# A change to a kernel

A Trainium2 kernel in raw Bass. Each change is traced through the code before it is run; then its result is given, and at the end why.

## The inputs

From the reference program:

~~~python
D_MODEL = 1024
BATCH = 1
SEQ = 1024
DEPTH = 2
N_EVEN = (DEPTH + 1) // 2
N_ODD = DEPTH // 2
DN_ALPHA = (2.0 * DEPTH) ** 0.25
DN_BETA = (8.0 * DEPTH) ** -0.25
RNN_WIDTH = D_MODEL // 2
RNN_HEADS = 8
RNN_HEAD_DIM = RNN_WIDTH // RNN_HEADS
CONV_WIDTH = 4
RG_C = 8.0
MLA_HEADS = 8
MLA_NOPE = 64
MLA_ROPE = 32
MLA_V = 64
MLA_Q_RANK = D_MODEL // 4
MLA_KV_RANK = D_MODEL // 8
MLA_WIDTH = MLA_HEADS * MLA_V
ROPE_THETA = 10000.0
Q_BLOCK = 128
AB_WIDTH = RNN_WIDTH + MLA_WIDTH
AB_IN = RNN_WIDTH + AB_WIDTH + MLA_Q_RANK + MLA_KV_RANK + MLA_ROPE
SSD_INNER = 2 * D_MODEL
SSD_HEAD_DIM = 64
SSD_HEADS = SSD_INNER // SSD_HEAD_DIM
SSD_GROUPS = 4
SSD_STATE = 128
SSD_CHUNK = 128
SSD_CONV_DIM = SSD_INNER + 2 * SSD_GROUPS * SSD_STATE
SSD_IN = SSD_INNER + SSD_CONV_DIM + SSD_HEADS
DEPTH_2 = 1
MIX_WIDTH = D_MODEL
ATTN_WIDTH = MIX_WIDTH // 2
SSM_WIDTH = MIX_WIDTH - ATTN_WIDTH
HEAD_DIM = 64
N_HEADS = ATTN_WIDTH // HEAD_DIM
BLOCK = 128
SSM_GROUP = 16
D_FF = 2816
def setup_inputs(seed=0):
    out = dict(first_inputs(seed))
    for name, value in second_inputs(seed + 1).items():
        if name != "x":
            out[name + "_2"] = value
    return out
def setup_inputs(seed=0):
    import zlib
    import numpy as np
    out = dict(_drawn_inputs(seed))
    spreads = {}
    factors = {'ab_conv_b': 2.693,
     'ab_gate_a_b': 8.0,
     'ab_gate_x_b': 8.0,
     'mla_q_norm': 8.0,
     'mla_kv_norm': 8.0,
     'ssd_conv_b': 4.148,
     'a_re_2': 200.0,
     'b_glu_2': 23.167,
     'ffn2_post_g_2': 3.542,
     'a_im_2': 33.296,
     'log_dt_2': 37.944,
     'b_re_2': 45.32,
     'b_im_2': 46.936,
     'c_re_2': 45.472,
     'c_im_2': 46.256}
    for name, (base, spread) in spreads.items():
        noise = np.random.default_rng([zlib.crc32(name.encode()), seed]).standard_normal(out[name].shape)
        drawn = base * np.exp(spread * noise) if base else spread * noise
        out[name] = __import__('jax').numpy.asarray(drawn.astype(out[name].dtype))
    for name, factor in factors.items():
        out[name] = (out[name] * factor).astype(out[name].dtype)
    return out
~~~

## The kernel

This version passes the check below. Parts that the changes do not touch are left out, as marked.

~~~python
from contextlib import ExitStack
import numpy as np
import concourse.bass as bass
from concourse import mybir
ACT = mybir.ActivationFunctionType
ALU = mybir.AluOpType
AX = mybir.AxisListType
F32 = mybir.dt.float32
F32R = mybir.dt.float32r
BF16 = mybir.dt.bfloat16
I32 = mybir.dt.int32
S = 1024
# ... lines 13 to 29 left out
class Queue:
# ... lines 31 to 52 left out
    def count(self):
        self.value, n = {}, 0
        for i, (_, signals) in enumerate(self.items):
# ... lines 56 to 83 left out
class Bank:
    def __init__(self, ap, index):
        self.ap = ap
        self.index = index
        self.free = []
# ... lines 89 to 92 left out
        self.free = free
# ... lines 94 to 96 left out
def flat(*tokens):
    out = []
    for t in tokens:
        if t is None:
            continue
        if isinstance(t, list):
            out += flat(*t)
        else:
            out.append(t)
    return out
def op(method):
    return lambda *a, **k: lambda e: method(e, *a, **k)
tt = op(lambda e, *a, **k: e.tensor_tensor(*a, **k))
# ... lines 110 to 155 left out
class Program:
    def __init__(self, nc, ctx, io, plan, kept):
# ... lines 158 to 163 left out
        self.PE, self.DV, self.AC, self.PO, self.SP, self.AD = (
            Queue(self.semaphore(n)) for n in ("pe", "dve", "act", "pool", "sp", "actdma"))
        ps = self.keep("ps", lambda: ctx.enter_context(nc.psum_tensor("ps", [128, 4096], F32)))
        self.ps = ps
        self.bank = [Bank(ps[:, 512 * i:512 * (i + 1)], i) for i in range(8)]
        self.page = [[] for _ in range(WORK_KB)]
        self.XH = self.at("XH", [128, 8, S], F32R, X_AT)
        self.XL = self.at("XL", [128, 8, S], F32R, X_AT + 32 * 1024)
        self.xready = [[[] for _ in range(8)] for _ in range(2)]
        self.xfree = [[[] for _ in range(8)] for _ in range(2)]
# ... lines 174 to 199 left out
    def take(self, name, shape, dt, kb):
        n = 1
        for s in shape[1:]:
            n *= s
        t = self.at(name, shape, dt, WORK_AT + kb * 1024)
        pages = range(kb, kb - (-n * (2 if dt == BF16 else 4) // 1024))
        assert pages[-1] < WORK_KB, (name, kb)
        free = []
        for p in pages:
            assert self.page[p] is not None, (name, p)
            free += [t for t in self.page[p] if t not in free]
            self.page[p] = None
        return Buf(t, pages, free)
# ... lines 213 to 218 left out
    def load(self):
        n = self.loaded
        s = n % NRAW
        name, _ = self.plan[n]
        free = self.split_done[n - NRAW] if n >= NRAW else None
        self.rawsem[s].dma(self.SP, self.raw[s][:, :, :].rearrange("p a b -> p (a b)"), self.io["units"][self.row[name]], free)
        self.loaded += 1
    def split(self, n):
# ... lines 227 to 230 left out
        free = self.unit_done[n - NSPLIT] if n >= NSPLIT else None
        if gain is None:
            th = self.AC(act(hi[:, :, :], raw[:, :, :], ACT.Copy), came, free)
            tl = self.DV(tt(lo[:, :, :], raw[:, :, :], hi[:, :, :].bitcast(F32), ALU.subtract), came, free, th)
        elif gain[1] == 1:
            g = self.col(gain[0])
            th = self.AC(act(hi[:, :, :], raw[:, :, :], ACT.Copy, scale=g), came, free, self.cols_ready)
            tl = self.DV(stt(lo[:, :, :], raw[:, :, :], g, hi[:, :, :].bitcast(F32), ALU.mult, ALU.subtract), came, free, th, self.cols_ready)
        elif gain[1] == 2:
            th, tl = [], []
            for k in range(2):
                g = self.col(gain[0] + k)
                half = slice(4 * k, 4 * (k + 1))
                th.append(self.AC(act(hi[:, half, :], raw[:, half, :], ACT.Copy, scale=g), came, free, self.cols_ready))
                tl = self.DV(stt(lo[:, half, :], raw[:, half, :], g, hi[:, half, :].bitcast(F32), ALU.mult, ALU.subtract), came, free, th[k], self.cols_ready)
            th = th[-1]
        else:
            ths = []
            for k in range(8):
                g = self.col(gain[0] + k)
                ths.append(self.AC(act(hi[:, k, :], raw[:, k, :], ACT.Copy, scale=g), came, free, self.cols_ready))
# ... lines 252 to 257 left out
    def pump(self):
        while len(self.units) < len(self.plan) and (len(self.units) < NSPLIT or len(self.unit_done) > len(self.units) - NSPLIT):
            while self.loaded < min(len(self.plan), len(self.units) + NRAW):
                self.load()
            self.split(len(self.units))
        while self.loaded < min(len(self.plan), len(self.units) + NRAW):
            self.load()
# ... lines 265 to 272 left out
    def done(self, token):
        self.unit_done.append(token)
# ... lines 275 to 282 left out
        PE = self.PE
        PE(mm(out, wh, xh, start=start, stop=False), *after)
        PE(mm(out, wh, xl, start=False, stop=False))
        return PE(mm(out, wl, xh, start=False, stop=stop))
# ... lines 287 to 319 left out
        io, DV, PO = self.io, self.DV, self.PO
# ... lines 321 to 326 left out
        t1 = DV(copy(self.mask_b[:, :], self.first_mask[:, :]), tm)
        t2 = DV(copy(self.ident_b[:, :], self.ident[:, :]), self.ident_ready)
# ... lines 329 to 356 left out
    def sum_state(self):
        return {"acc": self.acc_idle.pop(0), "n": 0, "ready": []}
# ... lines 359 to 361 left out
    def rstd(self, state, n, eps, bank, out, after_out, tok=None, after_tok=()):
        PE, DV, AC = self.PE, self.DV, self.AC
# ... lines 364 to 373 left out
        b.free = [t]
        t = DV(ts(y.bitcast(I32), v.bitcast(I32), -0.5, 1597463007.0, op0=ALU.mult, op1=ALU.add), t)
        for _ in range(3):
# ... lines 377 to 382 left out
        for _ in range(self.rate):
# ... lines 384 to 389 left out
        tc = AC(act(out, b.ap, ACT.Copy), tp, *after_out)
        b.free = [tc]
        return (tc, ttok) if tok is not None else tc
    def new_x(self, h, k, x, ready, square, bias=None):
        cut = slice(HALF * h, HALF * (h + 1))
        hi, lo = self.XH[:, k, cut], self.XL[:, k, cut]
        if bias is None:
            th = self.AC(act(hi, x, ACT.Copy), self.xfree[h][k], ready)
# ... lines 398 to 409 left out
        out, before = [], None
# ... lines 411 to 456 left out
    def tick(self, n=1):
        for _ in range(n * self.rate):
# ... lines 459 to 465 left out
    def layernorm(self, h, v, vready, total, g, b, bank, square, done):
        PE, DV, AC = self.PE, self.DV, self.AC
        rb = self.rb[h]
        ps = bank()
        tp = PE(mm(ps.ap, self.ones[:, :], self.acc[total["acc"]][:, :], start=True, stop=True), ps.free, total["ready"], self.ones_ready)
        self.sum_taken(total, tp)
        tm = AC(act(rb[:, :], ps.ap, ACT.Copy, scale=-1.0 / D), tp, self.rb_free[h])
        ps.free = [tm]
# ... lines 474 to 493 left out
        if sq:
            for _ in range(2 * self.rate):
# ... lines 496 to 506 left out
    def post_norm(self, h, y, ready, n, gain, bank, square, done, last=False):
        DV = self.DV
# ... lines 509 to 521 left out
        if last:
            out = []
            for k in range(8):
                a, t2, _ = tile(k)
# ... lines 526 to 531 left out
        if sq:
            for _ in range(2 * self.rate):
# ... lines 534 to 540 left out
    def project(self, unit, h, bank, M=128):
# ... lines 542 to 546 left out
    def half_tile(self, unit, h, bank, part, M=128):
# ... lines 548 to 553 left out
        DV, AC = self.DV, self.AC
# ... lines 555 to 579 left out
        t1 = DV(fill(csq[0:64, :], scale), csq.free)
# ... lines 581 to 585 left out
        DV = self.DV
# ... lines 587 to 596 left out
    def ab_columns(self):
        DV, AC = self.DV, self.AC
        d = self.dcols
        c, _ = self.columns["gate_a_b"]
        t = DV(ts(d[:, 0:8], self.cols[:, c:c + 8], 0.5, None, op0=ALU.mult), self.cols_ready)
        self.half_bias = [t]
        c, _ = self.columns["lam"]
        lam = self.cols[:, c:c + 4]
        neg, ex, z, z2, sp = d[:, 8:12], d[:, 12:16], d[:, 16:20], d[:, 20:24], d[:, 24:28]
        t1 = DV(ts(neg, lam, -1.0, None, op0=ALU.mult), self.cols_ready)
# ... lines 607 to 613 left out
    def ab_layer(self, square):
        PE, DV, AC, PO, SP, io = self.PE, self.DV, self.AC, self.PO, self.SP, self.io
# ... lines 616 to 631 left out
        for h in range(2):
# ... lines 633 to 635 left out
            tkv[h] = AC(act(ckv[:, cut], bank.ap, ACT.Copy), tp, ckv.free)
# ... lines 637 to 647 left out
        for h in range(2):
# ... lines 649 to 658 left out
            t5 = AC(act(krh[64:128, cut], s[64:128, :], ACT.Copy), t3, t4, krh.free)
# ... lines 660 to 670 left out
        for j in range(2):
            unit = self.unit(("ab", f"cq{j}"))
            for h in range(2):
# ... lines 674 to 676 left out
                tq[h][j] = AC(act(cq[:, j, cut], bank.ap, ACT.Copy), tp, cq.free)
# ... lines 678 to 697 left out
        for hd in range(8):
            qh, ql = out_[hd % 2]
            free = [(stage_sem[2 * (hd % 2)], stage_sem[2 * (hd % 2)].n), (stage_sem[2 * (hd % 2) + 1], stage_sem[2 * (hd % 2) + 1].n)] if hd >= 2 else flat(qh.free, ql.free, kr_saved if hd == 0 else None)
            parts = []
            for h in range(2):
                bank = self.next_bank(gemm)
                cut = slice(HALF * h, HALF * (h + 1))
                for j, u in enumerate((u0, u1)):
                    tp = self.mm3(bank.ap, u.hi[:, hd, :], u.lo[:, hd, :], cqh[:, j, cut], cql[:, j, cut], j == 0, j == 1,
# ... lines 707 to 710 left out
                t2 = AC(act(qh[:, cut], q[:, :], ACT.Copy), t1, free)
# ... lines 712 to 714 left out
            for j, b in enumerate((qh, ql)):
                saved.append(stage_sem[2 * (hd % 2) + j].dma(SP, io["s_q"][hd, j], b[:, :], parts))
# ... lines 717 to 724 left out
        for j in range(4):
# ... lines 726 to 728 left out
            for h in range(2):
# ... lines 730 to 732 left out
                t2 = AC(act(kh[:, cut], bank.ap, ACT.Copy), tp, free)
# ... lines 734 to 741 left out
        for i in range(8):
# ... lines 743 to 750 left out
            t2 = AC(act(v[:, :, 0:64], src, ACT.Copy), tp, free)
# ... lines 752 to 767 left out
    def latent(self, h, tiles, square, n, rb, ready):
# ... lines 769 to 771 left out
        for src, j, hi, lo in tiles:
# ... lines 773 to 776 left out
            t2 = self.AC(act(hh, s, ACT.Copy), t1, hi.free)
# ... lines 778 to 780 left out
    def rnn_in(self, i, xr, gemm):
        unit = self.unit(("ab", f"r{i}"))
        pad = self.PO(fill(xr[:, 0:3], 0.0), xr.free)
        out = [pad]
        for h in range(2):
            bank = self.next_bank(gemm)
            tp = self.project(unit, h, bank)
            t = self.AC(act(xr[:, 3 + HALF * h:3 + HALF * (h + 1)], bank.ap, ACT.Copy), tp, xr.free)
            bank.free = [t]
            out.append(t)
        self.done(tp)
        return out
    def rglru(self, xr, xr_ready, gemm):
        PE, DV, AC, SP = self.PE, self.DV, self.AC, self.SP
        d = self.dcols
        gates = self.ring(4, 5, 6)
        gh, gl = self.take("gth", [128, 8, 128], F32R, 77), self.take("gtl", [128, 8, 128], F32R, 81)
        unit = self.unit(("gates", 0))
        t = DV(copy(gh[:, :, :], unit.hi[:, :, :].bitcast(F32)), unit.ready, gh.free)
        t = tg = DV(copy(gl[:, :, :], unit.lo[:, :, :].bitcast(F32)), unit.ready, gl.free)
        self.done(t)
        gens = []
        for g in range(2):
            b = {n: self.take(f"{n}{g}", [128, S], F32R if n in ("xch", "xcl") else F32, 18 + 28 * g + 4 * i)
                 for i, n in enumerate(("xc", "xch", "xcl", "ta", "ti", "a", "z"))}
            b["y_sem"] = self.dmasem(f"yr{g}")
            gens.append(b)
        saved = []
        conv = [None] * 4
        free = [None, None]
        for i in range(4):
            b, x = gens[i % 2], xr[i % 2]
            xc, xch, xcl, ta, ti, a, z = (b[n] for n in ("xc", "xch", "xcl", "ta", "ti", "a", "z"))
            if i < 2:
                old = flat(*[b[n].free for n in ("xc", "xch", "xcl", "ta", "ti", "a", "z")])
            else:
                old = flat(free[i % 2])
            t = DV(ts(xc[:, :], x[:, 0:S], self.column("conv_w", i), self.column("conv_b", i), op0=ALU.mult, op1=ALU.add), xr_ready[i], old, self.cols_ready)
            for k in range(1, 4):
                t = DV(stt(xc[:, :], x[:, k:k + S], self.column("conv_w", 4 * k + i), xc[:, :], ALU.mult, ALU.add), t)
            conv[i] = t
            x.free = [t]
            t1 = AC(act(xch[:, :], xc[:, :], ACT.Copy), t, old)
            t2 = DV(tt(xcl[:, :], xc[:, :], xch[:, :].bitcast(F32), ALU.subtract), t1, old)
            if i + 2 < 4:
                xr_ready[i + 2] = self.rnn_in(i + 2, xr[i % 2], gemm)
            tz = []
            for w, dst in enumerate((ta, ti)):
                for h in range(2):
                    bank = self.next_bank(gates)
                    cut = slice(HALF * h, HALF * (h + 1))
                    tp = self.mm3(bank.ap, gh[:, 2 * i + w, :], gl[:, 2 * i + w, :], xch[:, cut], xcl[:, cut], True, True, bank.free, tg, t1, t2)
                    t = AC(act(dst[:, cut], bank.ap, ACT.Tanh, scale=0.5, bias=d[:, 4 * w + i:4 * w + i + 1]), tp, old, self.half_bias)
                    bank.free = [t]
                    tz.append(t)
            A, B = d[:, 28 + i:29 + i], d[:, 32 + i:33 + i]
            t_a = AC(act(a[:, :], ta[:, :], ACT.Exp, scale=A, bias=A), tz, self.decay_ready, old)
            t_T = AC(act(ta[:, :], ta[:, :], ACT.Tanh, scale=B, bias=B), t_a)
            t_z = AC(act(z[:, :], a[:, :], ACT.Square), t_a, old)
            t_z = DV(stt(z[:, :], z[:, :], 1.0, ta[:, :], ALU.add, ALU.mult), t_z, t_T)
            t_i = DV(stt(ti[:, :], ti[:, :], 1.0, xc[:, :], ALU.add, ALU.mult), tz)
            t_z = AC(act(z[:, :], z[:, :], ACT.Sqrt, scale=0.25, bias=self.tiny[:, 0:1]), t_z, self.tiny_ready)
            t_u = DV(tt(ti[:, :], ti[:, :], z[:, :], ALU.mult), t_i, t_z)
            t_h = DV(scan(ta[:, :], a[:, :], ti[:, :], 0.0, ALU.mult, ALU.add), t_u, t_a, t_z)
            unit = self.unit(("ab", f"g{i}"))
            for h in range(2):
                bank = self.next_bank(gemm)
                cut = slice(HALF * h, HALF * (h + 1))
                tp = self.project(unit, h, bank)
                t = AC(act(z[:, cut], bank.ap, ACT.Tanh, scale=0.5), tp, t_u)
                t = DV(stt(xc[:, cut], z[:, cut], 1.0, bank.ap, ALU.add, ALU.mult), t, t_i)
                bank.free = [t]
                t = DV(stt(a[:, cut], xc[:, cut], 0.5, ta[:, cut], ALU.mult, ALU.mult), t, t_h)
            self.done(tp)
            ty = b["y_sem"].dma(SP, self.io["s_y"][128 * i:128 * (i + 1), :], a[:, :], t)
            self.y_saved[i] = ty
            free[i % 2] = flat(ty, t)
        for g in range(2):
            for n in ("xc", "xch", "xcl", "ta", "ti", "a", "z"):
                self.give(gens[g][n], free[g])
        for i in range(2):
# ... lines 862 to 874 stand in the diff
        seq = [(hd, m) for hd in range(8) for m in range(4)]
        ops = {0: load(0), 1: load(1)}
        pfree = [flat(Pb.free)] * 8
        ptfree = [flat(pth[i].free, ptl[i].free) for i in range(NPT)]
        otfree = [b.free for b in otmp]
        yfree = [yb.free, yb.free]
        sbank = [(2, 3), (4, 5)]
        ready = {}
        later = []
        def scores(n, w):
            hd, m = seq[n]
            o = ops[hd]
            tab = table(hd)
            i = 2 * m + w
            nk = 128 * (i + 1)
            slot = 2 * (n % 4) + w
            b0 = sbank[w][0]
            banks = [self.bank[b] for b in sbank[w][:(nk + 511) // 512]]
            for c in range(0, nk, 512):
                width = min(512, nk - c)
                dst = self.ps[:, 512 * b0 + c:512 * b0 + c + width]
                pp = passes(o, slice(128 * i, 128 * (i + 1)), slice(c, c + width))
                for x, (l, r) in enumerate(pp):
                    tp = PE(mm(dst, l, r, start=x == 0, stop=x == len(pp) - 1), banks[c // 512].free, o["ready"])
            s = stat[:, slot:slot + 1]
            t = DV(ttr(P[i], self.ps[:, 512 * b0:512 * b0 + nk], tab[0][:, S - nk:S], scale=1.0, scalar=3.0e38, op0=ALU.add, op1=ALU.min, accum_out=s),
                   tp, pfree[i], tab[1])
            tab[2].append(t)
            for b in banks:
                b.free = [t]
            def exp():
                te = AC(act(P[i], P[i], ACT.Exp, scale=-1.0, bias=s, accum_out=stat[:, 8 + slot:9 + slot]), t)
                def normalise():
                    t = DV(recip(stat[:, 16 + slot:17 + slot], stat[:, 8 + slot:9 + slot]), te)
                    ready.setdefault(n, []).append(DV(ts(P[i], P[i], stat[:, 16 + slot:17 + slot], None, op0=ALU.mult), t))
                later.append(normalise)
            later.append(exp)
        def flush():
            now, later[:] = list(later), []
            for f in now:
                f()
# ... lines 916 to 922 stand in the diff
                    src = self.zero[:, :] if kt > i else P[i][:, 128 * kt:128 * (kt + 1)]
                    t = PE(tr(bank.ap[:, 256 * kb + 128 * w:256 * kb + 128 * (w + 1)], src, self.ident[:, :]),
                           bank.free, ready[n], self.ident_ready, self.zero_ready)
            ptile = bank.ap.rearrange("p (a b) -> p a b", a=2)
            th = AC(act(pth[s][:, :, :], ptile, ACT.Copy), t, ptfree[s])
            tl = DV(tt(ptl[s][:, :, :], ptile, pth[s][:, :, :].bitcast(F32), ALU.subtract), th, ptfree[s])
            bank.free = [tl]
            if g == m:
                pfree[2 * m] = pfree[2 * m + 1] = [t]
            return [th, tl]
        def values(k, tok):
# ... lines 934 to 940 stand in the diff
                v = o["v"][:, kt, :]
                PE(mm(out, v, pth[s][:, kb, :], start=kt == 0, stop=False), bank.free if kt == 0 else None, tok, o["ready"])
                tp = PE(mm(out, v, ptl[s][:, kb, :], start=False, stop=kt == 2 * m + 1))
            ptfree[s] = [tp]
            if g < m:
                return
            if m == 3:
                o["release"](tp)
                if hd + 2 < 8:
                    ops[hd + 2] = load(hd + 2)
            ot = otmp[n % 2]
            r0 = 64 * (hd % 2)
            def add():
                t1 = AC(act(ot[:, :], bank.ap[64:128, 0:256], ACT.Copy), tp, otfree[n % 2])
                t2 = DV(tt(yb[r0:r0 + 64, 256 * m:256 * (m + 1)], bank.ap[0:64, 0:256], ot[:, :], ALU.add), t1, yfree[m // 2])
                bank.free = [t2]
                otfree[n % 2] = [t2]
                if m % 2 == 1 and hd % 2 == 1:
                    yfree[m // 2] = finish(hd // 2, m // 2, yb, t2)
            add()
        groups = [(n, g) for n in range(len(seq)) for g in range(seq[n][1] + 1)]
        for n in range(2):
            for w in range(2):
                scores(n, w)
            flush()
        flush()
        token = {}
        for k, (n, g) in enumerate(groups):
            m = seq[n][1]
            token[k] = turn(k)
            flush()
            if n + 2 < len(seq):
                if g == 0:
# ... lines 974 to 984 stand in the diff
            self.give(ptl[i], ptfree[i])
        for i in range(2):
            self.give(otmp[i], otfree[i])
        self.give(yb, *yfree)
    def mla(self, saved):
        PE, DV, AC, SP, io = self.PE, self.DV, self.AC, self.SP, self.io
        mask = self.take("mla_mask", [128, S], F32, 40)
        mask_ready = self.dmasem("mask").dma(SP, mask[:, :], io["mask"], mask.free)
        gens = []
        for g in range(2):
            b = {n: self.take(f"mla_{n}{g}", [128, S], F32R, 20 * g + 4 * i) for i, n in enumerate(("qh", "ql", "kh", "kl"))}
            b["v"] = self.take(f"mla_v{g}", [128, 8, 128], F32R, 20 * g + 16)
            b["sem"] = [self.dmasem(f"mla{g}{i}") for i in range(7)]
            b["rope"] = [b["sem"][5 + i].dma(SP, b[n][64:128, :], io["s_kr"][i], saved, b[n].free) for i, n in enumerate(("kh", "kl"))]
            b["free"] = flat(*[b[n].free for n in ("qh", "ql", "kh", "kl", "v")])
            gens.append(b)
        def load(hd):
            b = gens[hd % 2]
            o = {"v": b["v"], "qh": b["qh"], "ql": b["ql"], "kh": b["kh"], "kl": b["kl"]}
            r = []
            for i, n in enumerate(("qh", "ql")):
                r.append(b["sem"][i].dma(SP, b[n][:, :], io["s_q"][hd, i], saved, b["free"]))
            for i, n in enumerate(("kh", "kl")):
                r.append(b["sem"][2 + i].dma(SP, b[n][0:64, :], io["s_k"][i, hd], saved, b["free"]))
            r.append(b["sem"][4].dma(SP, b["v"][:, :, :], io["s_v"][hd].rearrange("(a p) c -> p a c", p=128), saved, b["free"]))
            o["ready"] = r + b["rope"]
            def release(t):
                b["free"] = flat(t)
            o["release"] = release
            return o
        def passes(o, q, k):
            return [(o["qh"][:, q], o["kh"][:, k]), (o["qh"][:, q], o["kl"][:, k]), (o["ql"][:, q], o["kh"][:, k])]
        mask_used = []
        s = self.take("gate_s", [128, S], F32, 80)
        state = {"s_ready": [[], []], "s_free": [flat(s.free), flat(s.free)], "unit": None}
        def filler(n):
            if n % 8 not in (0, 4):
                return
            h = (n % 8) // 4
            bank = self.bank[(n + 1) % 2]
            if h == 0:
                state["unit"] = self.unit(("ab", f"g{4 + n // 8}"))
            tp = self.project(state["unit"], h, bank)
            cut = slice(HALF * h, HALF * (h + 1))
            t = AC(act(s[:, cut], bank.ap, ACT.Tanh, scale=0.5), tp, state["s_free"][h])
            t = DV(stt(s[:, cut], s[:, cut], 1.0, bank.ap, ALU.add, ALU.mult), t)
            bank.free = [t]
            state["s_ready"][h] = [t]
            if h == 1:
                self.done(tp)
        ysem = [self.dmasem(f"ymla{h}") for h in range(2)]
        def finish(pair, h, yb, t):
            cut = slice(HALF * h, HALF * (h + 1))
            t = DV(stt(yb[:, cut], s[:, cut], 0.5, yb[:, cut], ALU.mult, ALU.mult), t, state["s_ready"][h])
            state["s_free"][h] = [t]
            ty = ysem[h].dma(SP, io["s_y"][512 + 128 * pair:512 + 128 * (pair + 1), cut], yb[:, cut], t)
            self.y_saved[4 + pair] = flat(self.y_saved[4 + pair], ty)
            return [ty]
        self.attention(load, passes, lambda hd: (mask, mask_ready, mask_used), "ymla", filler, finish)
        self.give(mask, mask_used[-1:])
        self.give(s, *state["s_free"])
        for b in gens:
            for n in ("qh", "ql", "kh", "kl", "v"):
                self.give(b[n], b["free"])
    def ab_out(self, square):
        PE, DV, AC, SP, io = self.PE, self.DV, self.AC, self.SP, self.io
        y = [self.take(f"y{h}", [128, 8, HALF], F32, 16 * h) for h in range(2)]
        yl = [self.at(f"yl{h}", [128, 8, HALF], F32R, WORK_AT + 16384 * h) for h in range(2)]
        yh = [self.take(f"yh{h}", [128, 8, HALF], F32R, 32 + 16 * h) for h in range(2)]
        gemm = self.ring(0, 1, 2, 3)
        ready = [[None] * 8 for _ in range(2)]
        for h in range(2):
            for k in range(8):
                t = self.dmasem(f"y{8 * h + k}").dma(SP, y[h][:, k, :], io["s_y"][128 * k:128 * (k + 1), HALF * h:HALF * (h + 1)], self.y_saved[k], y[h].free)
                t1 = AC(act(yh[h][:, k, :], y[h][:, k, :], ACT.Copy), t, yh[h].free)
                t2 = DV(tt(yl[h][:, k, :], y[h][:, k, :], yh[h][:, k, :].bitcast(F32), ALU.subtract), t1)
                ready[h][k] = [t1, t2]
        self.output(("about", None), 8, yh, yl, ready, y, ("ab_g", "ab_b"), square, 64)
    def output(self, names, K, yh, yl, ready, place, ln, square, v_at):
        PE, DV = self.PE, self.DV
# ... lines 1065 to 1068 left out
        for h in range(2):
# ... lines 1070 to 1093 left out
            buf = v0 if h == 0 else place[0]
            self.start_beside(h, square, self.layernorm(h, v, vready, total, ln[0], ln[1], self.norm_bank, square, lambda out, buf=buf: self.give(buf, out)))
        for b in place[1:]:
# ... lines 1097 to 1099 left out
    def ffn(self, f, square, final):
        PE, DV, AC = self.PE, self.DV, self.AC
# ... lines 1102 to 1113 left out
        def into(banks, i, h):
# ... lines 1115 to 1131 left out
            th = AC(act(hi, g, ACT.Copy), t, hfree[slot][h])
# ... lines 1133 to 1155 left out
        def down(b, halves, closing):
            at, n = starts[b], blocks[b]
            units = [self.unit((f"down{f}", i)) for i in range(at, at + n)]
            for h in halves:
# ... lines 1160 to 1168 left out
                for e in range(8):
# ... lines 1170 to 1182 left out
                    if b == 0:
                        t = AC(act(a, bank.ap, ACT.Copy), tp, acc[h].free)
# ... lines 1185 to 1241 left out
        DV = self.DV
        both = lambda v: v.unsqueeze(1).to_broadcast([v.shape[0], 2] + list(v.shape[1:]))
        part = lambda v, i: v[:, i]
        t1 = DV(tt(tmp[0], a, both(b[0]), ALU.mult), *after)
        t2 = DV(tt(tmp[1], a, both(b[1]), ALU.mult), *after)
# ... lines 1247 to 1250 left out
        DV = self.DV
# ... lines 1252 to 1261 left out
    def paced(self, gen, n):
        while True:
            for _ in range(n):
# ... lines 1265 to 1267 left out
    def s5_setup(self):
        PE, DV, AC, SP, io = self.PE, self.DV, self.AC, self.SP, self.io
# ... lines 1270 to 1283 left out
        t1 = AC(act(ezr, zr, ACT.Exp), tr_, w)
        t_r8 = AC(act(r8, zr, ACT.Exp, scale=8.0), tr_, w)
        t2 = AC(act(th, zr, ACT.Tanh, scale=0.5), tr_, w)
# ... lines 1287 to 1324 left out
        for sl in range(4):
# ... lines 1326 to 1346 left out
            for i in range(2):
# ... lines 1348 to 1350 left out
                b.free = [AC(act(pst[i][:, :], b.ap, ACT.Copy), tp, pst[i].free)]
# ... lines 1352 to 1368 left out
            for a in range(2):
# ... lines 1370 to 1375 left out
                t1 = AC(act(kst[:, :, :], b.ap[0:16, :].rearrange("p (g x) -> p g x", g=4), ACT.Copy), tp, t_k)
# ... lines 1377 to 1388 left out
        t1 = DV(copy(w2[:, 0], ur), t_u, wp.free, t_fi)
        t2 = DV(ts(w2[:, 1], ui, -1.0, None, op0=ALU.mult), t_v, t_fi)
# ... lines 1391 to 1421 left out
    def mixer(self, square):
        PE, DV, AC, SP, io = self.PE, self.DV, self.AC, self.SP, self.io
# ... lines 1424 to 1438 left out
        def qk(e, halves):
            nonlocal count
            unit = self.unit(("mix", e), (gain, 8))
            for h in halves:
# ... lines 1443 to 1453 left out
                t1 = AC(act(hi[s][:, :], tmp[s][:, :], ACT.Copy), t, sfree[s])
# ... lines 1455 to 1472 left out
        for i in range(8):
# ... lines 1474 to 1490 left out
            t1 = AC(act(v[:, :, 0:64], src, ACT.Copy, scale=r), tp, free, self.rb_ready[h])
# ... lines 1492 to 1495 left out
        for _ in range(4):
# ... lines 1497 to 1514 left out
    def s5_in(self, gain, gemm):
        PE, DV, AC = self.PE, self.DV, self.AC
        U = self.s5_U = self.take("s5U", [128, 32, 8, 16], F32, 48)
        rc = self.s5_small[:, 26, 0:8]
        bank = self.norm_bank()
# ... lines 1520 to 1524 left out
        bank.free = [t_rc]
# ... lines 1526 to 1530 left out
        for j in range(8):
# ... lines 1532 to 1536 left out
            t = AC(act(U[:, :, j, :], bank.ap.rearrange("p (g c) -> p g c", g=32), ACT.Copy, scale=rc[:, j:j + 1]), tp, U.free, t_rc)
            bank.free = [t]
            t_u.append(t)
        for _ in range(4):
            self.done(tp)
        return t_u
    def s5_states(self, t_u):
        PE, DV, AC, SP, io = self.PE, self.DV, self.AC, self.SP, self.io
# ... lines 1545 to 1549 left out
        X = self.take("s5X", [128, 2, 4, 128], F32, 12)
# ... lines 1551 to 1568 left out
        for g0 in range(0, 32, 4):
# ... lines 1570 to 1572 left out
            t = AC(act(UT[:, g0:g0 + 4, :], b.ap.rearrange("p (g c) -> p g c", g=4), ACT.Copy), tp, UT.free)
# ... lines 1574 to 1578 left out
        Y = self.take("s5Y", [128, 8, 4, 2, 16], F32, 60)
        r8, t_r8 = self.r8
        vf = flat(*[b.free for b in v])
        xfree, yfree = X.free, Y.free
# ... lines 1583 to 1586 left out
        def outputs(sl):
            nonlocal t_o, xfree, yfree
            t_y = []
            for a in range(2):
# ... lines 1591 to 1598 left out
                t = AC(act(dst, b.ap.rearrange("p (q i c) -> p q i c", q=4, i=8), ACT.Gelu_apprx_tanh), tp, yfree)
# ... lines 1600 to 1606 left out
            for i0 in range(0, 8, 4):
# ... lines 1608 to 1611 left out
                t = AC(act(dst, b.ap.rearrange("p (i c) -> p i c", i=4), ACT.Copy), tp, yT.free)
# ... lines 1613 to 1615 left out
            yfree = [tp]
        before = iter(())
# ... lines 1618 to 1659 left out
        self.give(Y, yfree)
    def s5_out(self, gemm):
        DV, AC, SP, io = self.DV, self.AC, self.SP, self.io
        yT = self.s5_yT
        yh = self.take("s5yh", [128, 4, S], F32R, 32)
        yl = self.take("s5yl", [128, 4, S], F32R, 48)
        t_h = []
        for ct in range(4):
            t1 = AC(act(yh[:, ct, :], yT[:, ct, :], ACT.Copy), self.t_yT, yh.free)
            t2 = DV(tt(yl[:, ct, :], yT[:, ct, :], yh[:, ct, :].bitcast(F32), ALU.subtract), t1, yl.free)
            t_h.append([t1, t2])
        gt = [self.take(f"s5gt{i}", [128, S], F32, 64 + 4 * i) for i in range(2)]
        gsem = [self.dmasem(f"s5gt{i}") for i in range(2)]
        unit = None
        for e in range(4):
            if e % 2 == 0:
                unit = self.unit(("glu", e // 2))
            g = gt[e % 2]
            free = [(gsem[e % 2], gsem[e % 2].n)] if e >= 2 else g.free
            for h in range(2):
                bank = self.next_bank(gemm)
                cut = slice(HALF * h, HALF * (h + 1))
                for k in range(4):
                    w = 2 * k + e % 2
                    tp = self.mm3(bank.ap, unit.hi[:, w, :], unit.lo[:, w, :], yh[:, k, cut], yl[:, k, cut], k == 0, k == 3, bank.free, unit.ready, t_h[k])
                t = AC(act(g[:, cut], bank.ap, ACT.Tanh, scale=0.5, bias=self.column("b_glu", e)), tp, free, self.half_glu)
                bank.free = [t]
                t = DV(ts(g[:, cut], g[:, cut], 0.5, 0.5, op0=ALU.mult, op1=ALU.add), t)
                t = DV(tt(g[:, cut], g[:, cut], yT[:, e, cut], ALU.mult), t)
            if e % 2 == 1:
                self.done(tp)
            self.y_saved[4 + e] = gsem[e % 2].dma(SP, io["s_my"][512 + 128 * e:512 + 128 * (e + 1), :], g[:, :], t)
        self.give(yT, t)
        self.give(yh, tp)
        self.give(yl, tp)
        for i in range(2):
            self.give(gt[i], (gsem[i], gsem[i].n))
    def dilated_begin(self, saved):
        SP, io = self.SP, self.io
        tsem = [self.dmasem(f"dtab{i}") for i in range(2)]
        gens, tables = [], {}
        def place(g):
            b = {n: self.take(f"dil_{n}{g}", [128, S], F32R, 16 * g + 4 * i) for i, n in enumerate(("q", "kh", "kl"))}
            b["v"] = self.take(f"dil_v{g}", [128, 8, 128], F32R, 16 * g + 12)
            b["table"] = self.take(f"dtab{g}", [128, S], F32, [80, 36][g])
            b["sem"] = [self.dmasem(f"dil{g}{i}") for i in range(7)]
            b["free"] = flat(*[b[n].free for n in ("q", "kh", "kl", "v")])
            b["tab"] = flat(b["table"].free)
            gens.append(b)
        def load(hd):
            if hd == 0 and 0 in first:
                return first.pop(0)
            if hd < 2:
                place(hd)
            b = gens[hd % 2]
            o = {"v": b["v"], "q": b["q"], "kh": b["kh"], "kl": b["kl"]}
            r = []
            lo, hi = slice(0, 64), slice(64, 128)
            for i, (n, rows, src) in enumerate((("q", lo, io["s_mq"][0, hd]), ("q", hi, io["s_mq"][1, hd]),
                                                ("kh", lo, io["s_mk"][0, hd]), ("kh", hi, io["s_mk"][0, hd]),
                                                ("kl", lo, io["s_mk"][1, hd]), ("kl", hi, io["s_mk"][1, hd]))):
                r.append(b["sem"][i].dma(SP, b[n][rows, :], src, saved, b["free"]))
            t = tsem[hd % 2].dma(SP, b["table"][:, :], io["dmask"][hd], b["tab"])
            r.append(b["sem"][6].dma(SP, b["v"][:, :, :], io["s_mv"][hd].rearrange("(a p) c -> p a c", p=128), saved, b["free"]))
            o["ready"] = r
            used = []
            tables[hd] = (b["table"], t, used)
            def release(t):
                b["free"] = flat(t)
                b["tab"] = used[-1:]
            o["release"] = release
            return o
        first = {}
        first[0] = load(0)
        return load, gens, tables
    def dilated(self, begun):
        SP, io = self.SP, self.io
        load, gens, tables = begun
        def passes(o, q, k):
            return [(o["q"][:, q], o["kh"][:, k]), (o["q"][:, q], o["kl"][:, k])]
        ysem = [self.dmasem(f"ydil{h}") for h in range(2)]
        def finish(pair, h, yb, t):
            cut = slice(HALF * h, HALF * (h + 1))
# ... lines 1743 to 1749 stand in the diff
            self.give(b["table"], b["tab"])
    def mix_out(self, square):
        PE, DV, AC, SP, io = self.PE, self.DV, self.AC, self.SP, self.io
        y = [self.take(f"my{h}", [128, 8, HALF], F32, 16 * h) for h in range(2)]
        yl = [self.at(f"myl{h}", [128, 8, HALF], F32R, WORK_AT + 16384 * h) for h in range(2)]
        yh = [self.take(f"myh{h}", [128, 8, HALF], F32R, 32 + 16 * h) for h in range(2)]
        v0 = self.take("mixv0", [128, 8, HALF], F32, 64)
        ready = [[None] * 8 for _ in range(2)]
        for h in range(2):
            for k in range(8):
                t = self.dmasem(f"y{8 * h + k}").dma(SP, y[h][:, k, :], io["s_my"][128 * k:128 * (k + 1), HALF * h:HALF * (h + 1)], self.y_saved[k], y[h].free)
                t1 = AC(act(yh[h][:, k, :], y[h][:, k, :], ACT.Copy), t, yh[h].free)
                t2 = DV(tt(yl[h][:, k, :], y[h][:, k, :], yh[h][:, k, :].bitcast(F32), ALU.subtract), t1)
                ready[h][k] = [t1, t2]
        gemm = self.ring(0, 1, 2, 3)
        last = None
        for h in range(2):
            v, vfree = (v0.t, v0.free) if h == 0 else (self.at("mixv1", [128, 8, HALF], F32, WORK_AT), flat(last))
            sums = self.sum_state()
            vready = []
            for e in range(8):
                unit = self.unit(("mixout", e))
                bank = self.next_bank(gemm)
                for k in range(8):
                    tp = self.mm3(bank.ap, unit.hi[:, k, :], unit.lo[:, k, :], yh[h][:, k, :], yl[h][:, k, :], k == 0, k == 7,
                                  bank.free, unit.ready, ready[h][k])
                    if k % 4 == 3:
                        self.tick()
                t = AC(act(v[:, e, :], bank.ap, ACT.Copy), tp, vfree)
                bank.free = [t]
                self.done(tp)
                vready.append(flat(t, self.add_square(v[:, e, :], sums, t)))
            last = tp
            self.drain_beside()
            buf = v0 if h == 0 else y[0]
            self.start_beside(h, square, self.post_norm(h, lambda k, v=v: v[:, k, :], vready, sums, self.gain_at["mixpost"], self.norm_bank, square,
                                              lambda out, buf=buf: self.give(buf, out)))
        self.give(y[1], last)
        for b in yh:
            self.give(b, last)
    def ssd_layer(self, square, follow):
        PE, DV, AC, PO, SP, io = self.PE, self.DV, self.AC, self.PO, self.SP, self.io
        css = [self.take(f"css{i}", [96, HALF], BF16, 16 + i) for i in range(2)]
        tok = [self.take(f"tok{i}", [128, 6, 128], F32, 18 + 3 * i) for i in range(2)]
        zt = self.take("zt", [128, HALF], F32, 24)
        Bb = self.take("Bb", [128, HALF], F32, 26)
        Cb = [self.take(f"Cb{i}", [128, HALF], F32, 28 + 2 * i) for i in range(2)]
        BT, GT = self.take("BT", [128, HALF], F32, 32), self.take("GT", [128, HALF], F32, 34)
        xs = [self.take(f"xs{i}", [128, HALF], F32, 36 + 2 * i) for i in range(2)]
        pads = self.take("pads", [128, 2, HALF + 4], F32, 40)
        xf, xw = self.take("xf", [128, HALF], F32, 45), self.take("xw", [128, HALF], F32, 47)
        M = [self.take(f"M{i}", [128, HALF], F32, 49 + 2 * i) for i in range(2)]
        prev = self.take("prev", [128, HALF], F32, 53)
        E = self.take("E", [128, HALF], F32, 55)
        misc = self.take("ssd_misc", [128, 256], F32, 57)
        sto = self.take("ssd_sto", [128, 4, 128], F32, 58)
        y = self.take("ssd_y", [128, 4, HALF], F32, 60)
        yh = self.take("ssd_yh", [128, 4, HALF], F32R, 68)
        yl = self.take("ssd_yl", [128, 4, HALF], F32R, 76)
        pad = [pads[:, i, :] for i in range(2)]
        carry = misc[:, 0:72].rearrange("p (a b) -> p a b", b=3)
        hw = self.take_small("sconv_half", [128, 120])
        ea = misc[:, 72:104]
        pick = self.at("pick", [96, 32], BF16, WORK_AT + 57 * 1024 + 4 * 104)
        alog = misc[:, 120:152]
        c0 = self.columns["sconv_w"][0]
        t_pick = DV(copy(pick[:, :], self.sel[:, :]), self.sel_ready, misc.free)
        t_hw = DV(ts(hw[:, :], self.cols[:, c0:c0 + 120], 0.5, None, op0=ALU.mult), self.cols_ready)
        t = DV(fill(misc[:, 0:72], 0.0), misc.free)
        carry_ready = [t] * 24
        t_alog = self.dmasem("alog").dma(SP, alog, io["alog"], misc.free)
        t_ea = AC(act(ea, alog, ACT.Exp), t_alog)
        tri, tri_ready = self.tri, self.tri_ready
        gemm = self.ring(0, 1, 2)
        work = self.ring(3, 4)
        yd, st, yo = self.bank[5], self.bank[6], self.bank[7]
        next_work = lambda: self.next_bank(work)
        self.norm_bank_fn = next_work
        F = {n: flat(b.free) for n, b in (("B", Bb), ("C0", Cb[0]), ("C1", Cb[1]), ("BT", BT), ("GT", GT), ("xs0", xs[0]), ("xs1", xs[1]),
                                          ("pad0", pads), ("pad1", pads), ("xf", xf), ("xw", xw), ("M0", M[0]), ("M1", M[1]),
# ... lines 1830 to 1850 left out
        def steps(h):
# ... lines 1852 to 1865 left out
            t = tr_ = AC(act(raw, wb.ap[:, 0:128], ACT.Copy), tp, free)
# ... lines 1867 to 1901 left out
        def conv(o, out, free, hold):
# ... lines 1903 to 1909 left out
            t2 = AC(act(p[:, 3:3 + HALF], o.bank.ap, ACT.Copy), o.tp, F[f"pad{i}"])
# ... lines 1911 to 1929 left out
        def group_products(tb, C, tc):
# ... lines 1931 to 1933 left out
            t1 = AC(act(BT[:, :], wb.ap, ACT.Copy), tp, F["BT"])
# ... lines 1935 to 1940 left out
            t2 = AC(act(GT[:, :], wb.ap, ACT.Copy), tp, F["GT"])
# ... lines 1942 to 1998 left out
        def period(h, g, j, extras, pre=()):
# ... lines 2000 to 2005 left out
            step = lambda: next(pre.pop(0), None) if pre else None
# ... lines 2007 to 2031 left out
            t_xf = AC(act(xf[:, :], wb.ap, ACT.Copy), tp, F["xf"])
# ... lines 2033 to 2040 left out
            for r in range(2):
                hd = 2 * q + r
                wb = next_work()
                PE(mm(wb.ap, pick[:, hd:hd + 1].to_broadcast([96, 128]), cs[:, :], start=True, stop=False), wb.free, t_cs, t_pick)
                tp = PE(mm(wb.ap, self.ident_b[:, :], self.mask_b[:, :].unsqueeze(1).to_broadcast([128, 4, 128]), start=False, stop=True), self.mask_ready)
                for c in range(4):
                    t = AC(act(M[r][:, 128 * c:128 * (c + 1)], wb.ap[:, 128 * c:128 * (c + 1)], ACT.Exp, bias=s["ncs"][0][:, 32 * c + hd:32 * c + hd + 1]),
# ... lines 2048 to 2056 left out
            for _ in range(3):
# ... lines 2058 to 2104 left out
            extra = extras.pop(0) if extras else None
# ... lines 2106 to 2131 left out
            while extras:
                extra = extras.pop(0)
# ... lines 2134 to 2145 left out
        groups = {}
        def step_norm():
            if NORM and next(NORM[0], self.END) is self.END:
                NORM.pop(0)
        def normed(h, g, sums):
            s = groups[h, g] = {"v": groups[h, g - 1]["v"] if g else None, "h": h}
# ... lines 2152 to 2155 left out
            for j in range(5):
                now = None
                if j < 4:
                    t1 = DV(stt(y[:, j, :], y[:, j, :], self.column("ssd_norm", 4 * g + j), rb[:, :], ALU.mult, ALU.mult), t, yready[j], self.cols_ready)
                    now = j, AC(act(yh[:, j, :], y[:, j, :], ACT.Copy), t1, F["yh"])
# ... lines 2161 to 2184 left out
        def extra_out(h, g, i):
            o = Tile()
            o.h, o.g, o.i = h, g, i
            def first():
                o.s = groups[h, g]
                if g:
                    o.s["v"] = groups[h, g - 1]["v"]
# ... lines 2192 to 2215 left out
        for h in range(2):
            for g in range(4):
# ... lines 2218 to 2228 left out
                for j in range(4):
                    extras = []
                    for w in plan[j]:
                        if w == "o" and outs and (j or outs[0][2] != before):
                            extras.append(outs.pop(0))
                        elif w != "o" and bc:
                            extras.append(bc.pop(0))
# ... lines 2236 to 2248 left out
        for first, second, _ in outs:
# ... lines 2250 to 2257 left out
        for first, second, _ in [extra_out(1, 3, i) for i in range(4)]:
# ... lines 2259 to 2291 left out
    def finish_output(self, written):
# ... lines 2293 to 2299 left out
        self.SP.wait([(s, s.n) for s in self.dmasems.values() if s.n])
STAGES = ["ab", "ssd", "f1", "mix", "f2"]
def network_kernel(nc, units, cols, x, positions, alog, ident, sel, tri, ssd_mask, mask, dmask, s5, s5d, out, stages=STAGES):
# ... lines 2303 to 2314 left out
    with ExitStack() as ctx:
# ... lines 2316 to 2323 left out
        with nc.Block() as block:
            @block.sync
            def _(e):
                p.SP.play(e)
            @block.tensor
            def _(e):
                p.PE.play(e)
            @block.vector
            def _(e):
                p.DV.play(e)
            @block.scalar
            def _(e):
                p.AC.play(e)
            @block.gpsimd
            def _(e):
# ... lines 2339 to 2459 left out
~~~

## The check

Each version is built for the chip and then run in the instruction-level simulator with its race detector on. The run must end, and the outputs must be finite and agree with the reference within bounds. A version can fail by a data race, a semaphore race, a deadlock, NaN or inf, wrong values, a read of memory that it has not written, or a refusal by the build. The simulator fills memory that was never written with NaN and refuses most reads of bytes that still belong to an earlier tile.

## Change 1, to the kernel above

~~~diff
--- before.py
+++ after.py
@@ -862,13 +862,16 @@
             self.give(xr[i], xr[i].free)
         self.give(gh, free)
         self.give(gl, free)
-    def attention(self, load, passes, table, ybuf, filler, finish):
+    def attention(self, load, passes, table, ybuf, filler, finish, deep=False):
         PE, DV, AC = self.PE, self.DV, self.AC
         Pb = self.take(f"{ybuf}P", [128, 36, 128], F32, 44)
         P = [Pb[:, i * (i + 1) // 2:(i + 1) * (i + 2) // 2, :].rearrange("p a b -> p (a b)") for i in range(8)]
-        NPT = 3
-        pth = [self.take(f"{ybuf}pth{i}", [128, 2, 256], F32R, 62 + 4 * i) for i in range(NPT)]
-        ptl = [self.take(f"{ybuf}ptl{i}", [128, 2, 256], F32R, 64 + 4 * i) for i in range(NPT)]
+        NPT = 4 if deep else 3
+        lag = 2 if deep else 1
+        tbank = [6, 7, 1] if deep else [6, 7]
+        place = [62, 66, 70, 32]
+        pth = [self.take(f"{ybuf}pth{i}", [128, 2, 256], F32R, place[i]) for i in range(NPT)]
+        ptl = [self.take(f"{ybuf}ptl{i}", [128, 2, 256], F32R, place[i] + 2) for i in range(NPT)]
         yb = self.take(ybuf, [128, S], F32, 74)
         otmp = [self.take(f"{ybuf}ot{i}", [64, 256], F32, 78 + i) for i in range(2)]
         stat = self.stat
@@ -916,7 +919,7 @@
         def turn(k):
             n, g = groups[k]
             m = seq[n][1]
-            bank, s = self.bank[6 + k % 2], k % NPT
+            bank, s = self.bank[tbank[k % len(tbank)]], k % NPT
             for kb in range(2):
                 for w in range(2):
                     i, kt = 2 * m + w, 2 * g + kb
@@ -934,7 +937,7 @@
             n, g = groups[k]
             hd, m = seq[n]
             o, s = ops[hd], k % NPT
-            bank = self.bank[n % 2]
+            bank = self.bank[0 if deep else n % 2]
             out = bank.ap[:, 0:256]
             for kb in range(2):
                 kt = 2 * g + kb
@@ -974,11 +977,12 @@
                     scores(n + 2, 0)
                 if g == min(1, m):
                     scores(n + 2, 1)
-            if k:
-                values(k - 1, token.pop(k - 1))
+            if k >= lag:
+                values(k - lag, token.pop(k - lag))
             if g == min(1, m):
                 filler(n)
-        values(len(groups) - 1, token.pop(len(groups) - 1))
+        for k in range(len(groups) - lag, len(groups)):
+            values(k, token.pop(k))
         self.give(Pb, *pfree)
         for i in range(NPT):
             self.give(pth[i], ptfree[i])
@@ -1743,7 +1747,7 @@
             ty = ysem[h].dma(SP, io["s_my"][128 * pair:128 * (pair + 1), cut], yb[:, cut], t)
             self.y_saved[pair] = flat(self.y_saved[pair] if h else None, ty)
             return [ty]
-        self.attention(load, passes, lambda hd: tables[hd], "ydil", lambda n: None, finish)
+        self.attention(load, passes, lambda hd: tables[hd], "ydil", lambda n: None, finish, deep=True)
         for b in gens:
             for n in ("q", "kh", "kl", "v"):
                 self.give(b[n], b["free"])
~~~

### Trace

1. Inventory of the diff.
- Hunk 1: `attention` gains `deep=False`. It sets `NPT` 4 or 3, `lag` 2 or 1 and `tbank` `[6,7,1]` or `[6,7]`. `place` puts `pth[i]` at `place[i]` and `ptl[i]` at `place[i]+2`, so the fourth pair sits at KB 32 and 34.
- Hunk 2: `turn` picks its transpose bank as `tbank[k % len(tbank)]`.
- Hunk 3: `values` accumulates in bank 0 when deep, else in `n % 2`.
- Hunk 4: `values(k - lag, ...)` replaces `values(k - 1, ...)`, and the tail drains `lag` groups.
- Hunk 5: `dilated` passes `deep=True`; `mla` does not.

2. The call from `mla`. With `deep` false, `place[0:3]` is 62, 66, 70, equal to `62 + 4 * i`. `ptl` lands at 64, 68, 72. `tbank[k % 2]` gives banks 6 and 7, `k >= 1` equals `if k`, and the tail is `range(len-1, len)`. This call generates the same instructions as before.

3. Space for the fourth pair. `[128, 2, 256]` F32R is 512 elements, 2048 bytes, so `pth3` covers pages 32-33 and `ptl3` pages 34-35. In the dilated call:
- generation 0 takes 0-15 and its table 80-83;
- generation 1 takes 16-31 and its table 36-39;
- `Pb` is 36*128*4 = 18432 bytes, pages 44-61;
- the first three pairs take 62-73, `ydil` 74-77, `otmp` 78 and 79.

Nothing printed for this call overlaps 32-35.

4. Does an older tile still hold pages 32-35? `take` asserts `self.page[p] is not None`. The printed holder is `s5yh`, 16 KB at 32-47, released by `self.give(yh, tp)`. Attention already needs 36-39 and 44-47 out of that same tile, so it must have been given back before the call. The driver order and the other `mixer` takes are left out. On the printed lines the page set is available.

5. Are the old bytes finished with before `pth3` is written? `take` returns the page tokens as `free`, and `ptfree = [flat(pth[i].free, ptl[i].free) for i in range(NPT)]` now has four entries. The first write to slot 3 is `th` in `turn(3)` and carries `ptfree[3]`; `tl` carries it too. The `s5yh` token is the last PE matmul reading it. Both writes are therefore ordered behind the old reader.

6. Groups: m = 0..3 have 1, 2, 3, 4 groups, 10 per head and 80 in all. First trips:
- k=0: `turn(0)`, bank 6, slot 0, no values.
- k=1: bank 7, slot 1, no values.
- k=2: bank 1, slot 2, then `values(0)`.
- k=3: bank 6, slot 3, then `values(1)`.
- k=4: bank 7, slot 0, then `values(2)`.

`turn(4)` rewrites slot 0. Has its reader been recorded? `values(0)` ran at k=2 and set `ptfree[0] = [tp]`. In general `turn(k)` needs `values(k-4)`, while `values` through k-3 has been issued. A middle trip, k=41: slot 1, needs `values(37)`, issued at trip 39.

7. Transpose bank reuse. `turn(3)` returns to bank 6, last used at k=0. Its transposes wait `bank.free`, set to `[tl]` of `turn(0)`, and `tl` waits `th`. Both the ScalarE and VectorE reads precede the PE write. The Trainium skill's PSUM page asks for a guard by bank and quadrant, and this token covers the whole bank.

8. Does another user touch bank 1 in this call? Scores use `sbank = [(2, 3), (4, 5)]`, values use bank 0 only, and the dilated filler is `lambda n: None`. The filler that computes `self.bank[(n + 1) % 2]` belongs to `mla`. Earlier users of bank 1 leave their token in the same `Bank` object, which `turn(2)` waits on. No shared open accumulation group arises there.

9. Bank 0 as the only accumulator. For n=0 `values(0)` has kt 0 and 1, with `start=kt == 0` and stop at `2*m+1` = 1. `add()` runs immediately: `t1` reads partitions 64-127, `t2` waits `t1`, and `bank.free = [t2]`. The next tile starts in `values(1)`, whose kt=0 matmul waits `bank.free`. Later matmuls of a group follow it on PE, and the Trainium skill's TensorE page states that matmuls start and complete in program order. Groups of n are all processed before those of n+1, because `values` walks k in order. No `start` can clear an unfinished sum.

10. Could the longer lag make `ops` late? `ops[hd + 2] = load(hd + 2)` happens in the last values call of head hd. For head 0 that is k=9, now issued at trip 11, which is n=5 (head 1, m=1), g=0. Head 2 is first asked for by `scores(n + 2, 0)` at n=6 (head 1, m=2), trip 13. The entry exists two trips earlier, so no `KeyError`. At the last such reload, head 5 ends at k=59, values at trip 61; head 7 is first scored at trip 63.

11. Does the reload overwrite live operands? `o["release"](tp)` stores the final V matmul, which comes after every score matmul of that head on PE. `b["tab"] = used[-1:]` takes the last VectorE use of the table. All scores of the head were issued by trip 5 of its successor-free range (for head 0, by n=1's trips), long before release. The DMA's prior count has also been awaited by those scores, so its semaphore does not have two transfers in flight.

12. P reuse. `scores(n+2)` writes `P[2m'+w]`, last read by tile n-2 in its turns. Turns are not delayed: `if g == m: pfree[...] = [t]` is set in tile n-2's last turn, before any turn of n. The reads of `pth`/`ptl` moved, and those have their own tokens.

13. A cycle over bank 0? `values(1)` waits `t2`, which waits `t1`, PE's earlier `tp`, and `yfree`, which from head 2 on is a DMA that waits an earlier VectorE token. Each wait names an instruction already appended to its queue, so every edge points backwards in generation order. A deadlock needs a forward edge, and none is added.

14. Output order. `otmp[n % 2]` is guarded by `otfree`. `yb` writes wait `yfree[m // 2]`, replaced by `finish` in the same m and hd sequence as before. `finish` is only later by one trip.

15. The tail. At k=79 the loop issues `values(77)`; then `range(78, 80)` issues 78 and 79. Both tokens exist, since each `token[k]` is popped once. After that `ptfree[0..3]` hold their final PE reads, and the loop over `NPT` gives back the fourth pair. `mix_out` takes 32-47 for `myh0` and inherits these tokens.

16. Legality. The new tile has the shape and dtype of the existing three; transposes write four 128-column fp32 pieces, exactly the 2 KiB of bank 1. Every operand stays on the same engine.

17. Weighing. The riskiest new access is `pth3`/`ptl3` on pages 32-35; it is closed by the four-entry `ptfree`, with the `take` assertion guarding ownership. The single accumulator bank is closed by `bank.free = [t2]` before the next kt=0. The residual risk is a left-out holder of pages 32-35, which would refuse the build. The forecast is a pass.

Verdict before the run: it passes the check (chance of passing: 91 in 100).

### Result

The version passed the check.

## Why change 1 passed

A near version failed with a data race:

~~~text
PsumBankConflict: PSUM bank conflict (core 0): PE WRITE(ps) and the earlier DVE READ(ps) both use PSUM bank 0, partitions 0-31, and nothing orders them: the earlier instruction is DVE instruction #3707 and engine PE is only synchronized with DVE instructions through #3704.
Prior Instruction I-26374 : DVE TensorTensor wait:S[s_act]>=1634 out=[dt.float32@ydil_258_set:[[1024, 64], [1, 256]]] in=[dt.float32@ps_set:[[4096, 64], [1, 256]], dt.float32@ydilot0_259_set:[[256, 64], [1, 256]]] op=AluOpType.add  update:S[s_dve]++1
[cut]
~~~

From that version to this one:

~~~diff
--- before.py
+++ after.py
@@ -883,7 +883,4 @@
         yfree = [yb.free, yb.free]
         sbank = [(2, 3), (4, 5)]
-        obank = [Bank(self.bank[0].ap, 0) for _ in range(2)]
-        for b in obank:
-            b.free = self.bank[0].free
         ready = {}
         later = []
@@ -941,6 +938,6 @@
             hd, m = seq[n]
             o, s = ops[hd], k % NPT
-            bank, o0 = (obank[n % 2], 256 * (n % 2)) if deep else (self.bank[n % 2], 0)
-            out = bank.ap[:, o0:o0 + 256]
+            bank = self.bank[0 if deep else n % 2]
+            out = bank.ap[:, 0:256]
             for kb in range(2):
                 kt = 2 * g + kb
@@ -958,6 +955,6 @@
             r0 = 64 * (hd % 2)
             def add():
-                t1 = AC(act(ot[:, :], bank.ap[64:128, o0:o0 + 256], ACT.Copy), tp, otfree[n % 2])
-                t2 = DV(tt(yb[r0:r0 + 64, 256 * m:256 * (m + 1)], bank.ap[0:64, o0:o0 + 256], ot[:, :], ALU.add), t1, yfree[m // 2])
+                t1 = AC(act(ot[:, :], bank.ap[64:128, 0:256], ACT.Copy), tp, otfree[n % 2])
+                t2 = DV(tt(yb[r0:r0 + 64, 256 * m:256 * (m + 1)], bank.ap[0:64, 0:256], ot[:, :], ALU.add), t1, yfree[m // 2])
                 bank.free = [t2]
                 otfree[n % 2] = [t2]
@@ -987,6 +984,4 @@
         for k in range(len(groups) - lag, len(groups)):
             values(k, token.pop(k))
-        if deep:
-            self.bank[0].free = flat(obank[0].free, obank[1].free)
         self.give(Pb, *pfree)
         for i in range(NPT):
~~~

The riskiest place is PSUM bank 0, which in the deep call holds the output of every tile. `bank = self.bank[0 if deep else n % 2]` gives all tiles one `Bank` object. `add()` leaves `bank.free = [t2]`, and the next tile's first matmul waits `bank.free if kt == 0`. Since `t2` waits `t1`, both the ScalarE and VectorE reads finish before PE writes the bank again.

The near version kept two `Bank` objects over the same bank, at columns `256 * (n % 2)`. Of the bank's readers, a tile's first matmul then waited through `bank.free` only for those two tiles back. The message shows the result: a PE write to bank 0 against the DVE add reading `ydilot0`, an even tile, with PE synchronized only through DVE #3704 and not #3707. The PE instruction is cut; it is likely the following odd tile's matmul in the other half.

The deciding rule is that accesses by two engines to one PSUM bank and quadrant need ordering even at disjoint columns. It stands in the message and in the Trainium skill's PSUM page, which says to guard by bank × quadrant.

The other new resources also hold. Bank 1 has no other user in the dilated call. Slot `k % 4` is rewritten only after `values(k-4)` has recorded `ptfree`.

On a chip. No chip run of this version is shown, and a pass in the simulator leaves that open.

The trace in hindsight. The forecast was right. Step 9 decided it: one accumulator bank, closed by `bank.free = [t2]` before the next kt=0 matmul. Steps 6 and 7 close the slots and transpose banks.

Step 11 is false in "by trip 5 of its successor-free range": the last scores of head 0, n=3, are issued at n=1, g=1, which is trip k=2. Its conclusion stands, since the release comes at trip 11.

Steps 4 and 5 rested partly on left-out driver order and on `s5yh` being the previous holder of pages 32-35. The pass settles in the simulator that those pages were free and ordered.

To carry over. When a change moves alternating PSUM outputs into one bank, check that the next writer waits for the last reader of the whole bank, not only of its own columns.
